# A change to a kernel

A Trainium2 kernel in Tile. Each change is traced through the code before it is run; then its result is given, and at the end why.

## The inputs

From the reference program:

~~~python
D_MODEL = 2048
BATCH = 1
SEQ = 256
DEPTH = 2
DIFF_HEADS = 8
DIFF_HEAD_DIM = 64
DIFF_WIDTH = DIFF_HEADS * 2 * DIFF_HEAD_DIM
PARTIAL_ROPE_DIM = DIFF_HEAD_DIM // 4
MLA_HEADS = 8
MLA_Q_RANK = 512
MLA_KV_RANK = 256
MLA_NOPE_DIM = 128
MLA_ROPE_DIM = 64
MLA_V_DIM = 128
MLA_WIDTH = MLA_HEADS * MLA_V_DIM
IN_SIZES = (DIFF_WIDTH, DIFF_WIDTH, DIFF_WIDTH, MLA_Q_RANK, MLA_KV_RANK, MLA_ROPE_DIM, D_MODEL, D_MODEL)
IN_COLS = 3 * DIFF_WIDTH + MLA_Q_RANK + MLA_KV_RANK + MLA_ROPE_DIM + 2 * D_MODEL
D_FF = -((-8 * D_MODEL) // (3 * 256)) * 256
PLE_DIM = 256
ROPE_THETA = 500000.0
Q_BLOCK = 128
NORM_EPS = 1e-6
SUBLN_EPS = 1e-5
kernel_name = 'hybrid_diffattn_mla_gated_encoder'
_drawn_inputs = setup_inputs
def setup_inputs(seed: int = 0) -> dict:
    key = jax.random.key(seed)
    ks = iter(jax.random.split(key, 32))
    f32 = jnp.float32
    def w(shape, fan_in):
        return jax.random.normal(next(ks), shape, f32) * (fan_in ** -0.5)
    def gain(shape):
        return 1.0 + 0.02 * jax.random.normal(next(ks), shape, f32)
    x = jax.random.normal(next(ks), (BATCH, SEQ, D_MODEL), f32)
    p = jax.random.normal(next(ks), (DEPTH, BATCH, SEQ, PLE_DIM), f32)
    offsets = jax.random.randint(next(ks), (BATCH, 1), 0, SEQ, dtype=jnp.int32)
    positions = jnp.arange(SEQ, dtype=jnp.int32)[None, :] + offsets
    return {
        'x': x,
        'p': p,
        'positions': positions,
        'g_mix': gain((DEPTH, D_MODEL)),
        'w_in': w((DEPTH, D_MODEL, IN_COLS), D_MODEL),
        'lambda_q1': 0.1 * jax.random.normal(next(ks), (DEPTH, DIFF_HEAD_DIM), f32),
        'lambda_k1': 0.1 * jax.random.normal(next(ks), (DEPTH, DIFF_HEAD_DIM), f32),
        'lambda_q2': 0.1 * jax.random.normal(next(ks), (DEPTH, DIFF_HEAD_DIM), f32),
        'lambda_k2': 0.1 * jax.random.normal(next(ks), (DEPTH, DIFF_HEAD_DIM), f32),
        'g_subln': gain((DEPTH, 2 * DIFF_HEAD_DIM)),
        'g_q_latent': gain((DEPTH, MLA_Q_RANK)),
        'w_q_up': w((DEPTH, MLA_Q_RANK, MLA_HEADS * (MLA_NOPE_DIM + MLA_ROPE_DIM)), MLA_Q_RANK),
        'g_kv_latent': gain((DEPTH, MLA_KV_RANK)),
        'w_kv_up': w((DEPTH, MLA_KV_RANK, MLA_HEADS * (MLA_NOPE_DIM + MLA_V_DIM)), MLA_KV_RANK),
        'w_branch_diff': w((DEPTH, DIFF_WIDTH, D_MODEL), DIFF_WIDTH),
        'w_branch_mla': w((DEPTH, MLA_WIDTH, D_MODEL), MLA_WIDTH),
        'w_out': w((DEPTH, D_MODEL, D_MODEL), D_MODEL),
        'g_ffn': gain((DEPTH, D_MODEL)),
        'w_gate_up': w((DEPTH, D_MODEL, 2 * D_FF), D_MODEL),
        'w_down': w((DEPTH, D_FF, D_MODEL), D_FF),
        'w_ple_in': w((DEPTH, PLE_DIM, D_MODEL), PLE_DIM),
        'g_ple': gain((DEPTH, D_MODEL)),
        'w_ple_gate': w((DEPTH, D_MODEL, D_MODEL), D_MODEL),
        'g_final': gain((D_MODEL,)),
    }
def setup_inputs(seed=0):
    import zlib
    import numpy as np
    out = dict(_drawn_inputs(seed))
    spreads = {}
    factors = {'g_mix': 3.196,
     'g_subln': 5.048,
     'g_q_latent': 8.0,
     'g_kv_latent': 8.0,
     'g_ffn': 3.364,
     'g_ple': 153.422,
     'g_final': 23.891}
    for name, (base, spread) in spreads.items():
        noise = np.random.default_rng([zlib.crc32(name.encode()), seed]).standard_normal(out[name].shape)
        drawn = base * np.exp(spread * noise) if base else spread * noise
        out[name] = jnp.asarray(drawn.astype(out[name].dtype))
    for name, factor in factors.items():
        out[name] = (out[name] * factor).astype(out[name].dtype)
    return out
~~~

## The kernel

This version passes the check below. Parts that the changes do not touch are left out, as marked.

~~~python
import itertools
import math
from contextlib import ExitStack
import numpy as np
import concourse.bass as bass
import concourse.tile as tile
from concourse import mybir
from concourse._compat import with_exitstack
from concourse.masks import make_identity
F32 = mybir.dt.float32
F32R = mybir.dt.float32r
I32 = mybir.dt.int32
AF = mybir.ActivationFunctionType
ALU = mybir.AluOpType
AX = mybir.AxisListType
P = 128
T = 256
DM = 2048
NC = DM // P
DEPTH = 2
DH = 8
MH = 8
QR = 512
KVR = 256
DFF = 5632
NF = DFF // P
PLE = 256
THETA = 500000.0
EPS = 1e-6
SUB_EPS = 1e-5
MLA_SCALE = (128 + 64) ** -0.5
FF_PARTS = ((0, 14), (14, 28), (28, 44))
PT = 8
W_BUFS = 4
WARM = 8
BOTH = 14
PAD = 96 - 64 - 8
STEP = 48
FIRST = 7
NO_SYNC = mybir.DependencyInfo(mybir.DependencyClass.NoSync, mybir.DependencyReason.DATA)
TWO_PI = 2.0 * math.pi
C1 = 6.28125
C2 = float(np.float32(math.floor((TWO_PI - C1) * 2.0**20) / 2.0**20))
C3 = float(np.float32(TWO_PI - C1 - C2))
ROUND = 12582912.0
PI_IN = float(np.nextafter(np.float32(math.pi), np.float32(0)))
@with_exitstack
def encoder(ctx, tc, x, p, positions, cols, lams, wq, wk, wv, wcq, wckv, wkr, wga, wgb,
            w_q_up, w_kn, w_v, w_bd, w_bm, w_out, w_gate, w_up, w_down, w_pin, w_pg, rope_c, out):
    nc = tc.nc
    V, A, PE = nc.vector, nc.scalar, nc.tensor
    PSUM = bass.MemoryType.PSUM
    pool = lambda name, bufs=1, **k: ctx.enter_context(tc.tile_pool(name=name, bufs=bufs, **k))
    const = pool("const")
    wts = pool("wts")
    tmp = pool("tmp")
    stat = pool("stat")
    ps_mm = pool("ps_mm", 4, space=PSUM)
    ps_s = pool("ps_s", 2, space=PSUM)
    ps_at = pool("ps_at", 2, space=PSUM)
    def scratch(tag, bufs, n=T):
        return tmp.tile([P, n], F32, tag=tag, name=tag, bufs=bufs)
    def bank(ps=ps_at, tag="at", name="at", shape=(P, 2 * T)):
        return ps.tile(list(shape), F32, tag=tag, name=name)
    def tt(o, a, b, op):
        return V.tensor_tensor(out=o, in0=a, in1=b, op=op)
    def stt(o, a, s, b, op0, op1):
        return V.scalar_tensor_tensor(out=o, in0=a, scalar=s, in1=b, op0=op0, op1=op1)
    def ts(o, a, s1, s2, op0, op1=ALU.bypass):
        return V.tensor_scalar(out=o, in0=a, scalar1=s1, scalar2=s2, op0=op0, op1=op1)
    ua = [const.tile([P, 2 * T], F32R, name=f"ua{j}") for j in range(NC)]
    ub = [const.tile([P, 2 * T], F32R, name=f"ub{j}") for j in range(NC)]
    def slot(name):
        return lambda j, dt=F32: const.tile([P, 2, T], dt, tag=f"{name}{j}", name=f"{name}{j}")
    fa, fb, fc = slot("fa"), slot("fb"), slot("fc")
    def operand(t):
        return t.rearrange("p c t -> p (c t)")
    xT = const.tile([P, NC, T], F32, name="xT")
    gcol = const.tile([P, cols.shape[1] + PAD], F32, name="gcol")[:, : cols.shape[1]]
    rc = const.tile([P, rope_c.shape[1]], F32, name="rc")
    nc.scalar.dma_start(gcol, cols)
    off = {}
    at = 0
# ... lines 84 to 86 left out
    def g(name, i=0):
        return gcol[:, off[name] + i : off[name] + i + 1]
    ident = const.tile([P, P], F32, name="ident")
    make_identity(nc, ident)
    ones_r = const.tile([P, P], F32R, name="ones")
    ones = ones_r.bitcast(F32)
    V.memset(ones, 1.0)
    times = const.tile([P, 6], F32, name="times")
    for k in range(6):
# ... lines 96 to 101 left out
    def tables():
        V.tensor_copy(posf, posi)
        for i, name in enumerate("pm"):
            ang, k, r, a = (aside[j + i][:, m, :] for j in (1, 3) for m in range(2))
            ts(ang, posf, rc[:, 2 * i : 2 * i + 1], None, ALU.mult)
            ts(k, ang, 1.0 / TWO_PI, ROUND, ALU.mult, ALU.add)
            ts(k, k, ROUND, None, ALU.subtract)
            stt(r, k, -C1, ang, ALU.mult, ALU.add)
            stt(r, k, -C2, r, ALU.mult, ALU.add)
            stt(r, k, -C3, r, ALU.mult, ALU.add)
            yield
            ts(r, r, PI_IN, -PI_IN, ALU.min, ALU.max)
            stt(a, r, -1.0, r, ALU.mult, ALU.min)
            ts(a, a, math.pi / 2, None, ALU.add)
            cs = const.tile([P, T], F32, name="cos_" + name)
            sn = const.tile([P, T], F32, name="sin_" + name)
            A.activation(cs, a, AF.Sin)
            A.activation(sn, r, AF.Sin)
            ts(sn, sn, rc[:, 2 * i + 1 : 2 * i + 2], None, ALU.mult)
            got.extend([cs, sn])
            yield
    neg_lam = const.tile([P, DEPTH], F32, name="neg_lam")
    gsub = const.tile([P, DEPTH], F32, name="gsub")
    lam_s = const.tile([P, DEPTH, 2], F32, name="lam_s")
    lam_in = tmp.tile([P, 2, T], F32, tag="E", name="lam_in", bufs=2).rearrange("p l (f d) -> p l f d", f=4)
    def small_loads():
        for o, i in (
            (rc, rope_c),
            (posi, positions.to_broadcast([P, T])),
            (lam_in, lams.to_broadcast([P, DEPTH * 256]).rearrange("p (l f d) -> p l f d", l=DEPTH, f=4)),
        ):
            tc.keep_in_program_order(nc.sync.dma_start(o, i))
    def lambdas():
        prs = fb(2)
        for i in range(DEPTH):
            lam_init = 0.8 - 0.6 * math.exp(-0.3 * i)
            pr = prs[:, i, :128].rearrange("p (f d) -> p f d", f=2)
            tt(pr, lam_in[:, i, 0:2, :], lam_in[:, i, 2:4, :], ALU.mult)
            V.tensor_reduce(out=lam_s[:, i, :], in_=pr, axis=AX.X, op=ALU.add)
            A.activation(lam_s[:, i, :], lam_s[:, i, :], AF.Exp)
            tt(neg_lam[:, i : i + 1], lam_s[:, i, 1:2], lam_s[:, i, 0:1], ALU.subtract)
            ts(neg_lam[:, i : i + 1], neg_lam[:, i : i + 1], -lam_init, None, ALU.add)
            ts(gsub[:, i : i + 1], g("g_subln", i), 1.0 - lam_init, None, ALU.mult)
    def piece(src, n, high=0, low=0):
        w = wts.tile([P, PT * P], F32, tag="w32", name="w32", bufs=W_BUFS)
        lo = wts.tile([P, PT * P + 64], F32R, tag="wlo", name="wlo", bufs=3)[:, low : low + PT * P]
        if not step:
            step.append(wts.tile([P, STEP], F32, tag="step", name="step", bufs=1))
            nc.gpsimd.memset(step[0], 0.0)
        hi = wts.tile([P, PT * P + 64], F32R, tag="whi", name="whi", bufs=3)[:, high : high + PT * P]
        srcs = src if isinstance(src, list) else [src]
        m = n * P // len(srcs)
        for k, src in enumerate(srcs):
            dst = w[:, k * m : (k + 1) * m]
            if len(src.shape) == 3:
                dst = dst.rearrange("p (a b) -> p a b", a=src.shape[1])
            nc.sync.dma_start(dst, src)
        for k in range(len(srcs)):
            s = slice(k * m, (k + 1) * m)
            last_split[:] = A.activation(hi[:, s], w[:, s], AF.Copy), tt(lo[:, s], w[:, s], hi[:, s].bitcast(F32), ALU.subtract)
        if chores:
            with after_splits():
                chores.pop(0)()
        return hi, lo
    def squared(c):
        for j in range(c // 2, c // 2 + 2):
            sq0.append(fb(j))
            A.activation(sq0[j], xT[:, 2 * j : 2 * j + 2, :], AF.Square)
            if j:
                tt(sq0[0], sq0[0], sq0[j], ALU.add)
    last_split, last_mm, chores, sq0, step = [], [], [], [], []
    def after_splits():
        stack = ExitStack()
        for i in last_split:
            stack.enter_context(tc.issue_after(i.ins))
        return stack
    def emit(acc, hi, lo, at, us, first, last, inside=None):
        for j, u in enumerate(us):
            s, start, stop = slice((at + j) * P, (at + j + 1) * P), first and j == 0, last and j == len(us) - 1
            lead = PE.matmul(acc, hi[:, s], u, start=start, stop=False)
            if inside and inside[0] == j:
                with tc.issue_after(lead.ins):
                    inside[1]()
            rest = PE.matmul(acc[:, T:], lo[:, s], u[:, :T], start=False, stop=stop)
            if inside and inside[0] == j:
                tc.keep_in_program_order(rest)
    def product(src, us, inside=None):
        acc = bank(ps_mm, "mm", "mm")
        n = len(us)
        for a in range(0, n, PT):
            m = min(PT, n - a)
            hi, lo = piece(src[:, a * P : (a + m) * P], m)
            emit(acc, hi, lo, 0, us[a : a + m], a == 0, a + m == n, inside and (inside[0] - a, inside[1]))
        return acc
    def pair(src, us):
        n = len(us)
        hi, lo = piece(src.rearrange("n p m -> p n m"), 2 * n)
        for j in range(2):
            acc = bank(ps_mm, "mm", "mm")
            emit(acc, hi, lo, j * n, us, True, True)
            yield acc
    def joined(acc, o=None):
        t = scratch("join", 3)
        A.activation(t, acc[:, T:], AF.Copy)
        o = scratch("a", 4) if o is None else o
        tt(o, acc[:, :T], t, ALU.add)
        return o
    def split(u, src, gain=None):
        hi, lo = u[:, :T], u[:, T:]
        if gain is None:
            return A.activation(hi, src, AF.Copy), tt(lo, src, hi.bitcast(F32), ALU.subtract)
        return A.activation(hi, src, AF.Copy, scale=gain), stt(lo, src, gain, hi.bitcast(F32), ALU.mult, ALU.subtract)
    def rsqrt(src, n, eps, width):
        v, y, a = (stat.tile([P, 2 * DH], F32, tag="r" + s, name="r" + s, bufs=2)[:, :width] for s in "vya")
        ts(v, src, 1.0 / n, eps, ALU.mult, ALU.add)
        ts(y.bitcast(I32), v.bitcast(I32), -0.5, 1597463007.0, ALU.mult, ALU.add)
        for _ in range(3):
            stt(a, y, -0.5, y, ALU.mult, ALU.mult)
            tt(a, a, v, ALU.mult)
            stt(y, a, 1.5, y, ALU.add, ALU.mult)
        return y
    def rsqrt_column(src, y, tag):
        c = stat.tile([P, 3], F32, tag="c" + tag, name="c" + tag, bufs=1)
        h = stat.tile([P, 1], F32, tag="h" + tag, name="h" + tag, bufs=1)
        yield stt(c, times[:, :3], src, times[:, 3:], ALU.mult, ALU.add)
        yield ts(y.bitcast(I32), c[:, 0:1].bitcast(I32), -0.5, 1597463007.0 - 2.0**31, ALU.mult, ALU.add)
        for k in range(3):
            yield stt(h, y, c[:, k : k + 1], y, ALU.mult, ALU.mult)
            yield stt(y, h, -3.0, y, ALU.add, ALU.mult)
    def square_into(acc, src, first):
        if first:
            A.activation(acc, src, AF.Square)
        else:
            sq = scratch("sq", 2)
            A.activation(sq, src, AF.Square)
            tt(acc, acc, sq, ALU.add)
    def in_parts(sums):
        u = stat.tile([P, 2 * T], F32R, tag="sums", name="sums", bufs=1)
        split(u, sums)
        return u
    def row_norm(u):
        s = bank()
        for j in range(2):
            PE.matmul(s[:, :T], ones_r, u[:, j * T : (j + 1) * T], start=j == 0, stop=j == 1)
        v, a = (scratch("sh", 2) for _ in range(2))
        y = stat.tile([P, T], F32, tag="row", name="row", bufs=2)
        ts(v, s[:, :T], 1.0 / DM, EPS, ALU.mult, ALU.add)
        ts(y.bitcast(I32), v.bitcast(I32), -0.5, 1597463007.0, ALU.mult, ALU.add)
        for _ in range(3):
            stt(a, y, -0.5, y, ALU.mult, ALU.mult)
# ... lines 252 to 254 left out
    def column(row):
        t = scratch("sh", 2)
        c = stat.tile([P, 2], F32, tag="rcol", name="rcol", bufs=1)
        for b in range(2):
            tt(t[:, b * P : (b + 1) * P], row[:, b * P : (b + 1) * P], ident, ALU.mult)
        V.tensor_reduce(out=c, in_=t.rearrange("p (b t) -> p b t", b=2), axis=AX.X, op=ALU.add)
        return c
    def norm(sums, n):
        s = bank()
        for j, a in enumerate(sums):
            for b in range(2):
                PE.matmul(s[:, b : b + 1], a[:, b * P : (b + 1) * P], ones[:, 0:1], start=j + b == 0, stop=j + b == len(sums))
        return rsqrt(s[:, 0:2], n, EPS, 2)
    def spread(col, copied=True):
        s = bank()
        for b in range(2):
            PE.matmul(s[:, b * P : (b + 1) * P], col[:, b : b + 1].to_broadcast([P, P]), ident, start=b == 0, stop=b == 1)
        if not copied:
            return s[:, :T]
        row = stat.tile([P, T], F32, tag="row", name="row", bufs=2)
        A.activation(row, s[:, :T], AF.Copy)
        return row
    def normed(sums, *products):
        rows, parts = [], in_parts(sums)
        inside = (13, lambda: rows.append(row_norm(parts))), None, None
        got = [joined(product(w, us, inside=i)) for (w, us), i in zip(products, inside)]
        return rows[0], got
    def squares():
        return stat.tile([P, T], F32, tag="ssq", name="ssq", bufs=2)
    def stream(us, gain):
        acc = squares()
        def add(c):
            split(us[c], xT[:, c, :], g(gain, c))
            square_into(acc, xT[:, c, :], c == 0)
        return acc, add
    def accumulate(n, acc):
        tt(xT[:, n, :], xT[:, n, :], acc[:, :T], ALU.add)
        tt(xT[:, n, :], xT[:, n, :], acc[:, T:], ALU.add)
    krs = [const.tile([P, 2 * T], F32R, name=f"kr{j}") for j in range(2)]
# ... lines 294 to 317 left out
    def narrow(src, us):
        acc = bank(ps_mm, "mm", "mm")
        w = wts.tile([P, PT * P], F32, tag="w32", name="w32", bufs=W_BUFS)
        nc.sync.dma_start(w, src)
        w = w.rearrange("p (c m) -> p c m", m=64)
        for a in range(0, NC, PT):
            both = wts.tile([P, PT * P + 64], F32R, tag="whi", name="whi", bufs=3)[:, : PT * P]
# ... lines 325 to 331 left out
    def three(q, k):
        return [(q[:, :T], k[:, T:]), (q[:, T:], k[:, :T]), (q[:, :T], k[:, :T])]
    def scores(*maps):
        Ss = [bank(ps_s, "S", "S", (P, 2, T)) for _ in maps]
        for b in range(2):
            for j in range(len(maps[0])):
                for S, pairs in reversed(list(zip(Ss, maps))):
                    q, k = pairs[j]
                    PE.matmul(S[:, b, :], q[:, b * P : (b + 1) * P], k, start=j == 0, stop=j == len(pairs) - 1)
        return Ss
    def exps(S, E, scale):
        nm, sm, rs = (stat.tile([P, 2], F32, tag=t, name=t, bufs=4) for t in ("nm", "sm", "rsum"))
        V.tensor_reduce(out=nm, in_=S, axis=AX.X, op=ALU.max, negate=True)
        ts(nm, nm, scale, None, ALU.mult)
        for b in range(2):
            last_exp[0] = A.activation(E[:, b, :], S[:, b, :], AF.Exp, bias=nm[:, b : b + 1], scale=scale, accum_out=sm[:, b : b + 1])
        V.reciprocal(out=rs, in_=sm)
        return rs
    def turned(W, parts=False):
        tp = bank(shape=(P, 2, T))
        for kb in range(2):
            for b in range(2):
                PE.transpose(tp[:, kb, b * P : (b + 1) * P], W[:, b, kb * P : (kb + 1) * P], ident)
        wt = [tmp.tile([P, 2, T], F32R if parts else F32, tag="wt", name="wt", bufs=4) for _ in range(1 + parts)]
        A.activation(wt[0], tp, AF.Copy)
        if not parts:
            return wt[0]
        tt(wt[1], tp, wt[0].bitcast(F32), ALU.subtract)
        return wt
    def head(vals, kb, h):
        return vals[:, kb, h // 4, (h % 4) * P : (h % 4 + 1) * P]
    def weights(tag="E", dt=F32):
        return tmp.tile([P, 2, T], dt, tag=tag, name=tag, bufs=2)
# ... lines 365 to 367 left out
    def values(src, us, load=None):
        vals = stat.tile([P, 2, 2, 512], F32, tag="vals", name="vals", bufs=1)
# ... lines 370 to 373 left out
        banks = {}
# ... lines 375 to 402 left out
    for _ in range(WARM):
        PE.matmul(warm[:, :P], ones, ones, start=True, stop=True)
    def load(c, m):
        tc.keep_in_program_order(nc.sync.dma_start(xT[:, c : c + m, :], x[:, c : c + m, :]))
        for j in range(c, c + m):
            split(ua[j], xT[:, j, :], g("g_mix0", j))
    making, chunk = tables(), [0]
    for L in range(DEPTH):
        steps = values(wv[L], ua, None if L else load)
        for vd in steps:
            if L == 0:
# ... lines 414 to 424 left out
                with after_splits():
# ... lines 426 to 429 left out
                    R = row_norm(parts_)
# ... lines 431 to 436 left out
            if L:
                parts_ = in_parts(acc)
                next(steps)
                R = row_norm(parts_)
# ... lines 441 to 451 left out
        def queries_keys(h, *inside):
            for which, w in enumerate((wq, wk)):
                a = joined(product(w[L, h], ua, inside=(8, inside[which]) if inside else None))
                sh = scratch("sh", 2)
                V.stream_shuffle(sh, a, ROPE16)
                tt(sh, sh, sr, ALU.mult)
                tt(a, a, cr, ALU.mult)
                tt(a, a, sh, ALU.add)
                split(qk[h][which], a)
        cq, ckv = ub[8:12], ub[12:14]
        qn, kn, qr = [], [], ub[14:]
        def latent(us, w, raws):
            ss = squares()
            for c in range(len(us)):
                tt(raws[c], joined(product(w[L, c], ua)), R, ALU.mult)
                square_into(ss, raws[c], c == 0)
            return ss
        def latent_norm(us, gain, raws, col):
            rl = spread(col)
            for c in range(len(us)):
                stt(raws[c], raws[c], g(f"{gain}{L}", c), rl, ALU.mult, ALU.mult)
                split(us[c], raws[c])
        def keys_up(n):
            for acc in pair(w_kn[L, n : n + 2], ckv):
                kn.append(operand(fb(len(kn), F32R)))
                split(kn[-1], joined(acc))
        def queries_up(n):
            for acc in pair(w_q_up[L, n : n + 2], cq):
                if n < MH:
                    qn.append(operand(fa(len(qn), F32R)))
                    split(qn[-1], joined(acc))
                else:
                    if n > MH:
                        qr.append(operand(fc(len(qr) - 2, F32R)))
                    at = qr[len(qr) - 1] if n > MH else qr[ropes[0]]
                    rotated(joined(acc), cos_m, sin_m, at)
                    ropes[0] += 1
# ... lines 489 to 492 left out
        sq = latent(cq, wcq, rq)
# ... lines 494 to 496 left out
        def beside():
# ... lines 498 to 515 left out
            gate(wga, gate_a, next(todo))
        def gate(w, store, n):
            tt(store(n), joined(product(w[L, n], ua)), R, ALU.mult)
        def gate_a(n):
            if n < FIRST:
                return gate_tile(n)
            if n % 2 == 0 or n == FIRST:
                gas.append(fa(n // 2))
            return gas[-1][:, n % 2, :]
        def gate_tile(n):
            if n == len(early):
                early.append(scratch("sq", 2) if n < 2 else scratch("sig", 2) if n < 4 else stat.tile([P, T], F32, tag=f"early{n}", name=f"early{n}", bufs=1))
            return early[n]
        def gate_b(n):
            if n % 2 == 0:
                gbs.append(fb(n // 2))
            return gbs[n // 2][:, n % 2, :]
        gas, gbs, early = [], [], []
        todo = iter(range(2 * NC))
        def fill_gate():
            n = next(todo)
            gate(*((wga, gate_a, n) if n < NC else (wgb, gate_b, n - NC)))
        def sigmoid(sg):
            si = A.activation(sg, sg, AF.Sigmoid)
            tc.add_manual_dep(si.ins, last_exp[0].ins.name, NO_SYNC, reason="one change of tables")
        fill = beside()
        od, ods = [], ub[:8]
        ssd = stat.tile([P, 2 * DH], F32, tag="ssd", name="ssd", bufs=1)
        def diff_weights(h):
            q, k = qk[h]
            E = [weights(), weights("E1")]
            halves = [slice(c * 64, (c + 1) * 64) for c in range(2)]
            r = [exps(S, e, 0.125) for S, e in zip(scores(*(three(q[d], k[d]) for d in halves)), E)]
            ts(r[1], r[1], neg_lam[:, L : L + 1], None, ALU.mult)
            for b in range(2):
                A.activation(E[0][:, b, :], E[0][:, b, :], AF.Copy, scale=r[0][:, b : b + 1])
                stt(E[0][:, b, :], E[1][:, b, :], r[1][:, b : b + 1], E[0][:, b, :], ALU.mult, ALU.add)
            return E[0]
        def diff_out(h, W):
            wt = turned(W)
            yield
            o = bank()
            for b in range(2):
                for kb in range(2):
                    PE.matmul(o[:, b * P : (b + 1) * P], wt[:, kb, b * P : (b + 1) * P], head(vd, kb, h), start=kb == 0, stop=kb == 1)
            f = fa(h)
            od.append(f[:, 0, :])
            A.activation(od[h], o[:, :T], AF.Copy)
            for b in range(2):
                A.activation(f[:, 1, :P], od[h][:, b * P : (b + 1) * P], AF.Square, accum_out=ssd[:, 2 * h + b : 2 * h + b + 1])
        def settle(h0):
            rd = rsqrt(ssd[:, 2 * h0 : 2 * h0 + 8], P, SUB_EPS, 8)
            for h in range(h0, h0 + 4):
                t = bank()
                for b in range(2):
                    o, j = od[h][:, b * P : (b + 1) * P], 2 * (h - h0) + b
                    ts(o, o, rd[:, j : j + 1], None, ALU.mult)
                    PE.transpose(t[:, b * P : (b + 1) * P], o, ident)
                split(ods[h], t[:, :T], gsub[:, L : L + 1])
        def pipelined(weigh, put, heads, step):
            W = weigh(0)
            for h in range(heads):
                step()
                nxt = weigh(h + 1) if h + 1 < heads else None
                out = put(h, W)
                next(out)
                step()
                next(out, None)
                W = nxt
        pipelined(diff_weights, diff_out, DH, lambda: next(fill, None))
        for _ in fill:
            pass
        vm, = (v for v in values(w_v[L], ckv) if v is not None)
        oms = ub[8:]
        def mla_weights(h):
            E = weights()
            t = slice(h % 2 * T, (h % 2 + 1) * T)
            S, = scores(three(qn[h], kn[h]) + [(qr[h // 2][:, t], krs[1][:, t]), (qr[h // 2][:, t], krs[0][:, :T])])
            r = exps(S, E, MLA_SCALE)
            for b in range(2):
                ts(E[:, b, :], E[:, b, :], r[:, b : b + 1], None, ALU.mult)
            return E
        def mla_out(h, W):
            v = head(vm, slice(None), h)
            vs = weights("E1", F32R)
            vh, vl = vs[:, :, :P], vs[:, :, P:]
            A.activation(vh, v, AF.Copy)
            tt(vl, v, vh.bitcast(F32), ALU.subtract)
            wh, wl = turned(W, True)
            yield
            o = bank()
            for kb in range(2):
                for j, (a, b) in enumerate(((vh, wh), (vh, wl), (vl, wh))):
                    PE.matmul(o[:, :T], a[:, kb, :], b[:, kb, :], start=kb + j == 0, stop=kb + j == 3)
            split(oms[h], o[:, :T])
        pipelined(mla_weights, mla_out, MH, fill_gate)
        for n in todo:
            gate(wgb, gate_b, n - NC)
        ms, merged = ua, []
        for n in range(NC):
            ga = early[n] if n < FIRST else gas[n // 2 - FIRST // 2][:, n % 2, :]
            gb = gbs[n // 2][:, n % 2, :]
            with ExitStack() as stack:
                if n > 1:
                    stack.enter_context(tc.issue_after(merged[n - 2].ins))
                sigmoid(ga)
                sigmoid(gb)
# ... lines 623 to 626 left out
            tt(yd, yd, ym, ALU.add)
            merged.append(split(ms[n], yd)[0])
        acc, add = stream(ub, f"g_ffn{L}")
        for n in range(NC):
            accumulate(n, product(w_out[L, n], ms))
            add(n)
        R, pre = normed(acc, (w_gate[L, 0], ub), (w_up[L, 0], ub), (w_gate[L, 1], ub))
        pT, es = ua[14:], []
        raw = fb(0)
        nc.scalar.dma_start(raw, p[L])
        for c in range(2):
            split(pT[c], raw[:, c, :])
        for part, (f0, f1) in enumerate(FF_PARTS):
            for f in range(f0, f1):
                a = pre.pop(0) if pre else joined(product(w_gate[L, f], ub))
                tt(a, a, R, ALU.mult)
                s = scratch("sig", 2)
                A.activation(s, a, AF.Sigmoid)
                tt(a, a, s, ALU.mult)
                tt(a, a, R, ALU.mult)
                b = pre.pop(0) if pre else joined(product(w_up[L, f], ub))
                tt(b, b, a, ALU.mult)
                split(ua[f - f0], b)
            last = part == len(FF_PARTS) - 1
            if last:
                acc, add = stream(ub, f"g_ple{L}")
            for n in range(NC):
                accumulate(n, product(w_down[L, n][:, f0 * P : f1 * P], ua[: f1 - f0]))
                if part == 1 and n % 2 == 0:
                    es.append(fa(n // 2))
                    for j, acc_ in enumerate(pair(w_pin[L, n : n + 2], pT)):
                        joined(acc_, es[-1][:, j, :])
                if last:
                    add(n)
        R, pre = normed(acc, *((w_pg[L, n], ub) for n in range(3)))
        final = L == DEPTH - 1
        if final:
            acc = squares()
            def add(n):
                square_into(acc, xT[:, n, :], n == 0)
                A.activation(xT[:, n, :], xT[:, n, :], AF.Copy, scale=g("g_final", n))
        else:
            acc, add = stream(ua, f"g_mix{L + 1}")
        for n in range(NC - 2 * final):
            a = pre.pop(0) if pre else joined(product(w_pg[L, n], ub))
            tt(a, a, R, ALU.mult)
            s = scratch("sig", 2)
            A.activation(s, a, AF.Sigmoid)
            tt(s, s, es[n // 2][:, n % 2, :], ALU.mult)
            tt(xT[:, n, :], xT[:, n, :], s, ALU.add)
            add(n)
    def halves_of(t):
        return t.rearrange("p (h t) -> p h t", h=2)
    ends = (NC - 2, NC - 1)
    whole = {NC - 2: PT, NC - 1: 1}
    parts, banks, tiles_ = {}, {}, {}
    def matmul(*args, **kw):
        return tc.keep_in_program_order(PE.matmul(*args, **kw))
    for n in ends:
        parts[n] = [piece(w_pg[L, n][:, a * P : (a + PT) * P], PT) for a in (0, PT)]
        m = banks[n, 0] = bank(ps_mm, "mm", "mm")
        for j, u in enumerate(ub):
            w, (hi, lo) = slice(j % PT * P, (j % PT + 1) * P), parts[n][j // PT]
            if j < whole[n]:
                matmul(m, hi[:, w], u, start=j == 0, stop=False)
            else:
                matmul(halves_of(m)[:, :, :P], hi[:, w], halves_of(u)[:, :, :P], start=False, stop=False)
            matmul(m[:, T:], lo[:, w], u[:, :T], start=False, stop=j == NC - 1)
    for n in ends:
        m = banks[n, 1] = bank(ps_mm, "mm", "mm")
        for j in range(whole[n], NC):
            w = slice(j % PT * P, (j % PT + 1) * P)
            matmul(halves_of(m[:, :T]), parts[n][j // PT][0][:, w], halves_of(ub[j])[:, :, P:], start=j == whole[n], stop=j == NC - 1)
        tiles_[n] = [scratch(tag, bufs) for tag, bufs in (("join", 3), ("a", 4), ("sig", 2))]
    gains = []
    sqs = [scratch("sq", 2) for _ in range(2)]
    cols_ = [stat.tile([P, 1], F32, tag=f"fin{b}", name=f"fin{b}", bufs=1) for b in range(2)]
    def features(n, b):
        t = slice(b * P, (b + 1) * P)
        m, (rest, *buffers) = banks[n, 0], tiles_[n]
        a, s = (x[:, t] for x in buffers)
        first = n == NC - 2
        if b == 0:
            A.activation(rest if first else rest[:, :P], m[:, T:] if first else m[:, T : 3 * P], AF.Copy)
            if first:
                yield tt(rest, m[:, :T], rest, ALU.add)
                yield tt(a, rest[:, :P], R[:, t], ALU.mult)
            else:
                yield tt(a, m[:, :P], rest[:, :P], ALU.add)
                yield tt(a, a, R[:, t], ALU.mult)
        else:
            if not first:
                yield tt(rest[:, P:], m[:, P:T], rest[:, P:], ALU.add)
            m = banks[n, 1]
            yield tt(a, m[:, P:T], rest[:, P:], ALU.add)
            yield tt(a, m[:, :P], a, ALU.add)
            yield tt(a, a, R[:, t], ALU.mult)
        sigmoid_ = A.activation(s, a, AF.Sigmoid)
        if b == 0 and not first:
            with tc.issue_after(sigmoid_.ins):
                A.activation(rest[:, P:], m[:, 3 * P :], AF.Copy)
        yield tt(s, s, es[n // 2][:, n % 2, t], ALU.mult)
        x_ = xT[:, n, t]
        i = tt(x_, x_, s, ALU.add)
        A.activation(sqs[b][:, n % 2 * P : (n % 2 + 1) * P], x_, AF.Square)
        gains.append(A.activation(x_, x_, AF.Copy, scale=g("g_final", n)))
        yield i
    def transposed(b, q, into, c0=0, c1=4):
        for c in range(c0, c1):
            tc.keep_in_program_order(PE.transpose(into[:, c * P : (c + 1) * P], xT[:, 4 * q + c, b * P : (b + 1) * P], ident))
        return into
    def factors(b):
        s = bank()
        for j, a in enumerate((acc[:, b * P : (b + 1) * P], sqs[b][:, :P], sqs[b][:, P:])):
            matmul(s[:, 0:1], a, ones[:, 0:1], start=j == 0, stop=j == 2)
        return rsqrt_column(s[:, 0:1], cols_[b], f"fin{b}")
    def scaled(o, src, col, engine):
        if engine is A:
            A.activation(o, src, AF.Copy, scale=col)
        else:
            ts(o, src, col, None, ALU.mult)
    def store(b, q, srcs, col, engines):
        o = wts.tile([P, PT * P], F32, tag="w32", name="w32", bufs=W_BUFS)[:, : len(srcs) * 2 * T]
        for k, (src, engine) in enumerate(zip(srcs, engines)):
            scaled(o[:, k * 2 * T : (k + 1) * 2 * T], src, col, engine)
        tc.keep_in_program_order(nc.sync.dma_start(out[b, :, q * 2 * T : (q + len(srcs)) * 2 * T], o))
    def S_bank():
        return operand(bank(ps_s, "S", "S", (P, 2, T)))
    def mm_bank():
        return bank(ps_mm, "mm", "mm")
    def steps(which, n):
        for _ in range(n):
            tc.keep_in_program_order(next(which))
    for _ in features(NC - 2, 0):
        pass
    first, second, third = features(NC - 1, 0), features(NC - 2, 1), features(NC - 1, 1)
    for which, n in ((first, 2), (second, 1), (first, 2), (second, 2), (third, 3)):
        steps(which, n)
    column = factors(0)
    for which, n in ((column, 2), (third, 1), (column, 2), (second, 1), (column, 1), (second, 1), (column, 1), (third, 1), (column, 1), (third, 1), (column, 1)):
        steps(which, n)
    t0 = [transposed(0, q, get()) for q, get in enumerate((S_bank, S_bank, mm_bank, mm_bank))]
    t1 = [transposed(1, q, mm_bank()) for q in range(2)]
    steps(factors(1), 8)
    t1.append(transposed(1, 2, bank()))
    store(0, 0, t0[:1], cols_[0], (A,))
    with tc.issue_after(gains[-1].ins):
        for q, m in ((1, 1), (2, 2)):
            store(0, q, t0[q : q + m], cols_[0], (A, A))
    t1.append(transposed(1, 3, S_bank()))
    for q in (0, 2):
        store(1, q, t1[q : q + 2], cols_[1], (V, A))
COLS = [("g_mix0", 16), ("g_mix1", 16), ("g_ffn0", 16), ("g_ffn1", 16), ("g_ple0", 16), ("g_ple1", 16), ("g_final", 16),
        ("g_q_latent0", 4), ("g_q_latent1", 4), ("g_kv_latent0", 2), ("g_kv_latent1", 2), ("g_subln", 2)]
LATENT_ORDER = [q // 32 * 16 + q % 16 + q % 32 // 16 * 32 for q in range(64)]
def rope_constants():
    c = np.zeros((P, 4 + P), np.float32)
    f32 = np.float32
    for base, dim in ((0, 16), (2, 64)):
        inv = f32(THETA) ** (-np.arange(0, dim, 2, dtype=f32) / f32(dim))
        for q in range(P):
            d = q % 64 if dim < 64 else LATENT_ORDER[q % 64]
            if d < dim:
                c[q, base] = inv[d % (dim // 2)]
                c[q, base + 1] = -1.0 if d < dim // 2 else 1.0
    for q in range(P):
        for m in (q, q ^ 64):
            c[q, 4 + m] = 1.0
    return c
def tiles(w):
    d, k, n = w.shape
    w = w.reshape(d, k // P, P, n // P, P).transpose(0, 3, 2, 1, 4)
    return np.ascontiguousarray(w).reshape(d, n // P, P, k)
def wide(w):
    d, k, n = w.shape
    w = w.reshape(d, k // P, P, n // 512, 512).transpose(0, 3, 2, 1, 4)
    return np.ascontiguousarray(w).reshape(d, n // 512, P, k // P * 512)
def columns(v):
    return v.reshape(-1, P).T
def laid_out(a):
# ... lines 807 to 813 left out
    named = {f"{n}{i}": a[n][i] for n in ("g_mix", "g_ffn", "g_ple", "g_q_latent", "g_kv_latent") for i in range(DEPTH)}
    named["g_final"] = a["g_final"]
    named["g_subln"] = a["g_subln"]
    return {
        "x": np.ascontiguousarray(a["x"][0].T.reshape(NC, P, T).transpose(1, 0, 2)),
        "p": np.ascontiguousarray(a["p"][:, 0].transpose(0, 2, 1).reshape(DEPTH, 2, P, T).transpose(0, 2, 1, 3)),
        "positions": np.ascontiguousarray(a["positions"]),
        "cols": np.ascontiguousarray(np.concatenate([columns(named[n]) for n, _ in COLS], axis=1)),
        "lams": np.ascontiguousarray(np.stack([a["lambda_q1"], a["lambda_q2"], a["lambda_k1"], a["lambda_k2"]], axis=1).reshape(1, -1)),
        "wq": tiles(z[0]), "wk": tiles(z[1]), "wv": wide(z[2]), "wcq": tiles(z[3]), "wckv": tiles(z[4]),
        "wkr": np.ascontiguousarray(z[5][:, :, LATENT_ORDER].reshape(DEPTH, NC, P, 64).transpose(0, 2, 1, 3)).reshape(DEPTH, P, NC * 64), "wga": tiles(z[6]), "wgb": tiles(z[7]),
        "w_q_up": tiles(np.concatenate([flat(up[..., :128]), flat(up[..., 128:][..., LATENT_ORDER])], axis=2)),
        "w_kn": tiles(flat(kv[..., :128])), "w_v": wide(flat(kv[..., 128:])),
        "w_bd": tiles(a["w_branch_diff"]), "w_bm": tiles(a["w_branch_mla"]), "w_out": tiles(a["w_out"]),
        "w_gate": tiles(a["w_gate_up"][:, :, :DFF]), "w_up": tiles(a["w_gate_up"][:, :, DFF:]),
        "w_down": tiles(a["w_down"]), "w_pin": tiles(a["w_ple_in"]), "w_pg": tiles(a["w_ple_gate"]),
        "rope_c": rope_constants(),
    }
def kernel(**inputs):
    import concourse.bacc as bacc
    from concourse.bass_utils import run_bass_kernel_spmd
    nc = bacc.Bacc("TRN2", target_bir_lowering=False, num_devices=1, dynamic_dma_scratch_size=8192)
    arrays, args = {}, []
    for name, a in laid_out(inputs).items():
        arrays[f"in_{name}"] = a
        args.append(nc.dram_tensor(f"in_{name}", a.shape, mybir.dt.from_np(a.dtype), kind="ExternalInput").ap())
    args.append(nc.dram_tensor("out_y", (2, P, DM), F32, kind="ExternalOutput").ap())
    with tile.TileContext(nc, schedule_with_timeline_sim=True) as tc:
        encoder(tc, *args)
    r = run_bass_kernel_spmd(nc, [arrays], core_ids=[0])
    y = r.results[0]["out_y"]
    return np.ascontiguousarray(y).reshape(1, T, DM)
~~~

## The check

Each version is built for the chip and then run in the instruction-level simulator with its race detector on. The run must end, and the outputs must be finite and agree with the reference within bounds. A version can fail by a data race, a semaphore race, a deadlock, NaN or inf, wrong values, a read of memory that it has not written, or a refusal by the build. The simulator fills memory that was never written with NaN and refuses most reads of bytes that still belong to an earlier tile. Tile gives a tile its slot at its first write; tiles of one tag take their slots in the order in which the code first writes them, while other ready work may be reordered; a deadlock over slots is found when the kernel is built.

## Change 1, to the kernel above

~~~diff
--- before.py
+++ after.py
@@ -37,6 +37,7 @@
 PAD = 96 - 64 - 8
 STEP = 48
 FIRST = 7
+LEAD = 5
 NO_SYNC = mybir.DependencyInfo(mybir.DependencyClass.NoSync, mybir.DependencyReason.DATA)
 TWO_PI = 2.0 * math.pi
 C1 = 6.28125
@@ -678,36 +679,37 @@
     def halves_of(t):
         return t.rearrange("p (h t) -> p h t", h=2)
     ends = (NC - 2, NC - 1)
-    whole = {NC - 2: PT, NC - 1: 1}
-    parts, banks, tiles_ = {}, {}, {}
+    parts, banks, tiles_, outs = {}, {}, {}, {}
+    pinned = tc.keep_in_program_order
     def matmul(*args, **kw):
-        return tc.keep_in_program_order(PE.matmul(*args, **kw))
-    for n in ends:
+        return pinned(PE.matmul(*args, **kw))
+    def act(*args, **kw):
+        return pinned(A.activation(*args, **kw))
+    def both_blocks(n):
         parts[n] = [piece(w_pg[L, n][:, a * P : (a + PT) * P], PT) for a in (0, PT)]
         m = banks[n, 0] = bank(ps_mm, "mm", "mm")
         for j, u in enumerate(ub):
             w, (hi, lo) = slice(j % PT * P, (j % PT + 1) * P), parts[n][j // PT]
-            if j < whole[n]:
-                matmul(m, hi[:, w], u, start=j == 0, stop=False)
+            if j == 0:
+                matmul(m, hi[:, w], u, start=True, stop=False)
             else:
                 matmul(halves_of(m)[:, :, :P], hi[:, w], halves_of(u)[:, :, :P], start=False, stop=False)
             matmul(m[:, T:], lo[:, w], u[:, :T], start=False, stop=j == NC - 1)
-    for n in ends:
-        m = banks[n, 1] = bank(ps_mm, "mm", "mm")
-        for j in range(whole[n], NC):
+        tiles_[n] = [scratch(tag, bufs) for tag, bufs in (("join", 3), ("a", 4), ("sig", 2))]
+    def second_block(n, j0, j1):
+        if j0 == 1:
+            banks[n, 1] = bank(ps_mm, "mm", "mm")
+        m = halves_of(banks[n, 1][:, :T])
+        for j in range(j0, j1):
             w = slice(j % PT * P, (j % PT + 1) * P)
-            matmul(halves_of(m[:, :T]), parts[n][j // PT][0][:, w], halves_of(ub[j])[:, :, P:], start=j == whole[n], stop=j == NC - 1)
-        tiles_[n] = [scratch(tag, bufs) for tag, bufs in (("join", 3), ("a", 4), ("sig", 2))]
-    gains = []
-    sqs = [scratch("sq", 2) for _ in range(2)]
-    cols_ = [stat.tile([P, 1], F32, tag=f"fin{b}", name=f"fin{b}", bufs=1) for b in range(2)]
+            matmul(m, parts[n][j // PT][0][:, w], halves_of(ub[j])[:, :, P:], start=j == 1, stop=j == NC - 1)
     def features(n, b):
         t = slice(b * P, (b + 1) * P)
         m, (rest, *buffers) = banks[n, 0], tiles_[n]
         a, s = (x[:, t] for x in buffers)
         first = n == NC - 2
         if b == 0:
-            A.activation(rest if first else rest[:, :P], m[:, T:] if first else m[:, T : 3 * P], AF.Copy)
+            act(rest if first else rest[:, :P], m[:, T:] if first else m[:, T : 3 * P], AF.Copy)
             if first:
                 yield tt(rest, m[:, :T], rest, ALU.add)
                 yield tt(a, rest[:, :P], R[:, t], ALU.mult)
@@ -721,61 +723,78 @@
             yield tt(a, m[:, P:T], rest[:, P:], ALU.add)
             yield tt(a, m[:, :P], a, ALU.add)
             yield tt(a, a, R[:, t], ALU.mult)
-        sigmoid_ = A.activation(s, a, AF.Sigmoid)
+        act(s, a, AF.Sigmoid)
         if b == 0 and not first:
-            with tc.issue_after(sigmoid_.ins):
-                A.activation(rest[:, P:], m[:, 3 * P :], AF.Copy)
+            act(rest[:, P:], m[:, 3 * P :], AF.Copy)
         yield tt(s, s, es[n // 2][:, n % 2, t], ALU.mult)
         x_ = xT[:, n, t]
-        i = tt(x_, x_, s, ALU.add)
-        A.activation(sqs[b][:, n % 2 * P : (n % 2 + 1) * P], x_, AF.Square)
-        gains.append(A.activation(x_, x_, AF.Copy, scale=g("g_final", n)))
-        yield i
+        yield tt(x_, x_, s, ALU.add)
+        act(sqs[b][:, n % 2 * P : (n % 2 + 1) * P], x_, AF.Square)
+        act(x_, x_, AF.Copy, scale=g("g_final", n))
+        yield None
+    sqs = [scratch("sq", 2) for _ in range(2)]
+    cols_ = [stat.tile([P, 1], F32, tag=f"fin{b}", name=f"fin{b}", bufs=1) for b in range(2)]
+    def step(which, n=1):
+        for _ in range(n):
+            i = next(which)
+            if i is not None:
+                pinned(i)
+    def summed(s, terms, start, stop):
+        for j, a in enumerate(terms):
+            matmul(s[:, 0:1], a, ones[:, 0:1], start=start and j == 0, stop=stop and j == len(terms) - 1)
     def transposed(b, q, into, c0=0, c1=4):
         for c in range(c0, c1):
-            tc.keep_in_program_order(PE.transpose(into[:, c * P : (c + 1) * P], xT[:, 4 * q + c, b * P : (b + 1) * P], ident))
+            pinned(PE.transpose(into[:, c * P : (c + 1) * P], xT[:, 4 * q + c, b * P : (b + 1) * P], ident))
         return into
-    def factors(b):
-        s = bank()
-        for j, a in enumerate((acc[:, b * P : (b + 1) * P], sqs[b][:, :P], sqs[b][:, P:])):
-            matmul(s[:, 0:1], a, ones[:, 0:1], start=j == 0, stop=j == 2)
-        return rsqrt_column(s[:, 0:1], cols_[b], f"fin{b}")
-    def scaled(o, src, col, engine):
-        if engine is A:
-            A.activation(o, src, AF.Copy, scale=col)
-        else:
-            ts(o, src, col, None, ALU.mult)
-    def store(b, q, srcs, col, engines):
-        o = wts.tile([P, PT * P], F32, tag="w32", name="w32", bufs=W_BUFS)[:, : len(srcs) * 2 * T]
-        for k, (src, engine) in enumerate(zip(srcs, engines)):
-            scaled(o[:, k * 2 * T : (k + 1) * 2 * T], src, col, engine)
-        tc.keep_in_program_order(nc.sync.dma_start(out[b, :, q * 2 * T : (q + len(srcs)) * 2 * T], o))
+    def store(b, q, src, *engines):
+        if q % 2 == 0:
+            outs[b] = wts.tile([P, PT * P], F32, tag="w32", name="w32", bufs=W_BUFS)
+        o = outs[b][:, q % 2 * 2 * T : (q % 2 + 1) * 2 * T]
+        m = 2 * T // len(engines)
+        for k, engine in enumerate(engines):
+            k = slice(k * m, (k + 1) * m)
+            if engine is A:
+                act(o[:, k], src[:, k], AF.Copy, scale=cols_[b])
+            else:
+                pinned(ts(o[:, k], src[:, k], cols_[b], None, ALU.mult))
+        pinned(nc.sync.dma_start(out[b, :, q * 2 * T : (q + 1) * 2 * T], o))
     def S_bank():
         return operand(bank(ps_s, "S", "S", (P, 2, T)))
     def mm_bank():
         return bank(ps_mm, "mm", "mm")
-    def steps(which, n):
-        for _ in range(n):
-            tc.keep_in_program_order(next(which))
-    for _ in features(NC - 2, 0):
-        pass
-    first, second, third = features(NC - 1, 0), features(NC - 2, 1), features(NC - 1, 1)
-    for which, n in ((first, 2), (second, 1), (first, 2), (second, 2), (third, 3)):
-        steps(which, n)
-    column = factors(0)
-    for which, n in ((column, 2), (third, 1), (column, 2), (second, 1), (column, 1), (second, 1), (column, 1), (third, 1), (column, 1), (third, 1), (column, 1)):
-        steps(which, n)
+    for n in ends:
+        both_blocks(n)
+    step(features(NC - 2, 0), 5)
+    pinned(tt(acc[:, :P], acc[:, :P], sqs[0][:, :P], ALU.add))
+    sums = [bank() for _ in range(2)]
+    summed(sums[0], [acc[:, :P]], True, False)
+    step(features(NC - 1, 0), 5)
+    second_block(NC - 2, 1, NC)
+    second_block(NC - 1, 1, LEAD)
+    summed(sums[0], [sqs[0][:, P:]], False, True)
+    second_block(NC - 1, LEAD, NC)
+    second, third = (features(n, 1) for n in ends)
+    column = rsqrt_column(sums[0][:, 0:1], cols_[0], "fin0")
+    for which, n in ((third, 1), (second, 3), (column, 3), (second, 1), (column, 1), (second, 2), (column, 1), (third, 1), (column, 1), (third, 1), (column, 1), (third, 1), (column, 1)):
+        step(which, n)
     t0 = [transposed(0, q, get()) for q, get in enumerate((S_bank, S_bank, mm_bank, mm_bank))]
-    t1 = [transposed(1, q, mm_bank()) for q in range(2)]
-    steps(factors(1), 8)
-    t1.append(transposed(1, 2, bank()))
-    store(0, 0, t0[:1], cols_[0], (A,))
-    with tc.issue_after(gains[-1].ins):
-        for q, m in ((1, 1), (2, 2)):
-            store(0, q, t0[q : q + m], cols_[0], (A, A))
-    t1.append(transposed(1, 3, S_bank()))
-    for q in (0, 2):
-        store(1, q, t1[q : q + 2], cols_[1], (V, A))
+    summed(sums[1], [acc[:, P:], sqs[1][:, :P]], True, False)
+    t1 = [transposed(1, 0, mm_bank(), 0, 2)]
+    step(third)
+    store(0, 0, t0[0], A)
+    step(third, 2)
+    store(0, 1, t0[1], V)
+    summed(sums[1], [sqs[1][:, P:]], False, True)
+    transposed(1, 0, t1[0], 2, 4)
+    column = rsqrt_column(sums[1][:, 0:1], cols_[1], "fin1")
+    step(column, 8)
+    t1.append(transposed(1, 1, mm_bank()))
+    for q in (2, 3):
+        store(0, q, t0[q], A)
+    for q, get in ((2, bank), (3, S_bank)):
+        t1.append(transposed(1, q, get()))
+    for q in range(4):
+        store(1, q, t1[q], V, A)
 COLS = [("g_mix0", 16), ("g_mix1", 16), ("g_ffn0", 16), ("g_ffn1", 16), ("g_ple0", 16), ("g_ple1", 16), ("g_final", 16),
         ("g_q_latent0", 4), ("g_q_latent1", 4), ("g_kv_latent0", 2), ("g_kv_latent1", 2), ("g_subln", 2)]
 LATENT_ORDER = [q // 32 * 16 + q % 16 + q % 32 // 16 * 32 for q in range(64)]
~~~

### Trace

1. The hunks in order.
 - `LEAD = 5` is a new constant.
 - `whole` goes; `outs` and `pinned` arrive, and `act` pins ScalarE instructions.
 - `both_blocks(n)` loads two pieces (tags `w32`, `wlo`, `whi`), opens one `mm` bank, and does only j == 0 over the full width; for j ≥ 1 it covers the first 128 columns of each half.
 - `second_block(n, j0, j1)` opens the second `mm` bank and handles j = 1..15 for both n.
 - `features` pins its activations and ends with `yield None`.
 - `step` replaces `steps`; `summed` replaces `factors`.
 - `store` writes half of a `w32` tile per q.
 - The main sequence is reordered: `at` banks `sums`, `S` and `mm` banks for the transposes.

2. Names. `step` was the list that `piece` tests with `if not step:`, and `def step(which, n=1)` now rebinds it in the same scope. Does `piece`, called later from `both_blocks`, break? A function is truthy, so `not step` is False and `step.append` is skipped. The memset already ran on the first piece. `column` is rebound only after the last use of the function of that name. `sqs` and `cols_` are assigned before the first `step(features(...))`. These names close.

3. Generator lengths.
 - `features(14, 0)` yields rest, a·R, s, x, None: 5, and 5 are taken.
 - `features(15, 0)` yields a, a·R, s, x, None: 5, and 5 are taken.
 - `features(14, 1)` yields a, a, a·R, s, x, None: 6, taken as 3 + 1 + 2.
 - `features(15, 1)` yields 7, taken as 4 in the list, then 1, then 2.
 - `rsqrt_column` yields 8, taken as 3 + 1 + 1 + 1 + 1 + 1 for block 0 and 8 for block 1.
 No StopIteration arises.

4. The sums. Block 0 takes acc (with `sqs[0][:, :P]` added by VectorE) plus `sqs[0][:, P:]`. Block 1 takes acc, `sqs[1][:, :P]` and `sqs[1][:, P:]`. Each square is written by a `features` call before its matmul. The group in `sums[0]` stays open across matmuls in `mm` banks. Could another start flag clear its bits? The Trainium skill's PSUM page puts the cleared zero region at the output's own bank, and no other start lands in the banks of `sums` while their groups are open. The sums are right.

5. The mathematics of the split product. For j = 0 the full-width start matmul covers both blocks of hi·u. For j ≥ 1 the first blocks go to bank 0 and the second blocks to bank 1, and lo·u_hi goes full width to `m[:, T:]`. Block 1 of n = 14 adds `banks[14, 1][:, P:T]`, `rest[:, P:]` and `banks[14, 1][:, :P]`, which is complete. Values agree, provided each hi piece is still present when `second_block` reads it.

6. PSUM slots. `mm` has 4: `banks[14,0]`, `banks[15,0]`, `banks[14,1]`, `banks[15,1]`, then `t0[2]`, `t0[3]`, `t1[0]`, `t1[1]`. `banks[14,0]` is last read in `features(14, 0)`; `banks[15,0]` by the first step of `third`; `banks[14,1]` by the first three steps of `second`; `banks[15,1]` by the third step of `third`. All precede the reuse in code order. `at` has 2: `sums[0]`, `sums[1]`, then `t1[2]`, after the column for block 0 has read `sums[0]`. `S` serves `t0[0]`, `t0[1]`, then `t1[3]`, after `store(0, 0, ...)`. No backward wait there.

7. Slots of tag `whi`. `piece` takes `hi = wts.tile(..., tag="whi", name="whi", bufs=3)`, and the diff leaves that line alone. The tail makes four pieces:
 - A: n = 14, a = 0 (j 0..7)
 - B: n = 14, a = 8 (j 8..15)
 - C: n = 15, a = 0
 - D: n = 15, a = 8
 First writes come in that order, so A, B and C fill the three slots, and D needs the slot of A. When is A released? A tile's release depends on all of its accessors.

8. Readers of A. In `both_blocks(14)`, j = 0..7 read `hi` and are done early. Then `second_block(NC - 2, 1, NC)` reads `parts[n][j // PT][0][:, w]`; for j = 1..7, j // 8 = 0, which is A's hi. So A has seven more readers, issued through `matmul`, hence `pinned`. For j = 8..15 it reads B.

9. Readers of D. `both_blocks(15)` uses `parts[15][1]` for j = 8..15: first `matmul(halves_of(m)[:, :, :P], hi[:, w], ...)` at j = 8, also pinned on TensorE. In the code, `for n in ends: both_blocks(n)` finishes before `second_block(NC - 2, 1, NC)` is reached. Program order among pinned TensorE instructions thus puts D's reader at j = 8 ahead of the reader of A at n = 14, j = 1.

10. The cycle by hand. D's hi is written by `A.activation(hi[:, s], w[:, s], AF.Copy)`, which waits for A's slot. A's slot waits for the matmuls of `second_block(14)`, j = 1..7. Those are pinned behind `both_blocks(15)` at j = 8..15, which reads D. Each waits on the next. Does any other route free a slot? B is read by `second_block(14)` at j = 8..15 and C by `second_block(15)` at j = 1..7, so both are held later still. A fourth slot does not exist.

11. Did the removed code have the same wait? There `whole[14] = PT`, so the second bank of n = 14 started at j = 8 and read only B; A was finished inside the first loop, and D took A's slot. B, C and D then fit the three slots until the second blocks. Dropping `whole` is what adds A's late readers. A second path to the cycle exists as well: `second_block(14)` follows `features(15, 0)`, whose inputs come from `banks[15, 0]`, complete only at j = 15, which needs D; and `summed(sums[0], ...)` is pinned between them on TensorE.

12. Tag `wlo` has 3 slots too, but lo is read only inside `both_blocks`, so A's lo frees in time. `w32` has 4, and each piece's w32 is released by its split.

13. `store(1, q, t1[q], V, A)` has VectorE and ScalarE read halves of one bank. The Trainium skill's PSUM page states that such overlapping reads collide, but Tile serializes two engines on one bank within a tensor, so that closes. Both engines may read PSUM; the outputs are SBUF halves that do not overlap, and the DMA of each half follows its own writes.

14. Weighing. Banks, generators, sums and stores close. The `whi` cycle of steps 7 to 10 holds on any schedule that respects the pinned order, and is met while slots are assigned, before any simulation. The forecast is a deadlock over slots found at the build.

Verdict before the run: it deadlocks (chance of passing: 4 in 100).

### Result

The version deadlocked.

~~~text
DeadlockException: Deadlock detected!
Tile whi_29023 (needed by I-29025, InstActivation from kernel.py::162) is waiting for a slot of tag 'whi' (without tag= or offset=, a tile's tag is its name) of pool 'wts' (bufs=3); all of that tag's slots are held by whi_28969, whi_28975, whi_29017.
If the tiles on a line above must be live at the same time, raise bufs= for their tag or give some of them another tag.
  line 860, in kernel: with tile.TileContext(nc, schedule_with_timeline_sim=True) as tc:
~~~

## Trying a fix

Steps 7 to 10 found this fault. `whi_29025`'s role belongs to tile `whi_29023`, piece D, written by I-29025; held `whi_28969`, `whi_28975` and `whi_29017` are A, B and C. A repair must place A's late readers before D's first reader; a fourth slot would cost more SBUF.

~~~diff
--- before.py
+++ after.py
@@ -763,6 +763,7 @@
     def mm_bank():
         return bank(ps_mm, "mm", "mm")
-    for n in ends:
-        both_blocks(n)
+    both_blocks(NC - 2)
+    second_block(NC - 2, 1, PT)
+    both_blocks(NC - 1)
     step(features(NC - 2, 0), 5)
     pinned(tt(acc[:, :P], acc[:, :P], sqs[0][:, :P], ALU.add))
@@ -770,5 +771,5 @@
     summed(sums[0], [acc[:, :P]], True, False)
     step(features(NC - 1, 0), 5)
-    second_block(NC - 2, 1, NC)
+    second_block(NC - 2, PT, NC)
     second_block(NC - 1, 1, LEAD)
     summed(sums[0], [sqs[0][:, P:]], False, True)
~~~

A's last readers, j = 1 to 7, now precede both pieces of n = 15, so D can take A's slot while B and C stay. The group in `banks[14, 1]` opens earlier and stays open, but in its own bank, with its start at j = 1 and stop at j = 15 kept. Four `mm` banks still suffice, and no space is added. A later fault hidden by the build error remains the main risk. Chance of passing: 88 in 100.

The patched version passed the check.

The run confirms that placing A's last reads earlier breaks the cycle; the patched version was not run on a chip. The patch cures the fault, but pins the j = 1 to 7 matmuls of n = 14 ahead of `both_blocks(NC - 1)`, giving up that part of the change's order. "`whi_29025`'s role" is wrong: I-29025 is an instruction, and no such tile is named. "A repair must" is too strong: the message also offers more `bufs` for `whi` or another tag, and whether either fits was not tried.

## Why change 1 failed

The rule is Tile's release rule: a tile's slot passes on only after the tile's last access, so the build deadlocks when the releasing reads of every slot are ordered behind a reader of the tile that waits for a slot. Here A's reads at j = 1 to 7, like the later reads of B and C, were pinned behind D's first reader. The message names the tag and the holders of its slots but does not state that rule. Before the change, `whole[NC - 2] = PT` kept every read of the first hi piece inside the first loop.

On a chip. The build stops while the instructions are being ordered, so no program exists and nothing reaches a chip.

The trace in hindsight. The trace's forecast was right. Steps 7 to 10 decided it.

Step 6, "`banks[14,1]` by the first three steps of `second`": two steps read that bank; the third is `tt(a, a, R[:, t], ALU.mult)`.

Step 11, "A second path to the cycle exists as well", gives a wrong route for it. `second_block(NC - 2, 1, NC)` reads only hi tiles and `ub`, nothing that `features(NC - 1, 0)` writes. Nor is `summed` "pinned between them": `summed(sums[0], [acc[:, :P]], True, False)` stands before `step(features(NC - 1, 0), 5)`.

The patched version's passing run also settles the doubts on `step`, generator counts, sums and stores in the simulator.

To carry over. When a change moves reads of rotating tiles behind the first writes of more tiles of the same tag, count the tiles that still have accesses to come at each new first write against `bufs`, and check whether the releasing reads are ordered, by pins or by data, behind readers of the new tile.
